# A change to a kernel

A Trainium2 kernel in raw Bass. Each change is traced through the code before it is run; then its result is given, and at the end why.

## The inputs

From the reference program:

~~~python
D_MODEL = 1024
BATCH = 1
SEQ = 256
DEPTH = 2
GRID_W = 64
Q_BLOCK = 128
HEAD_DIM = 64
ROPE_THETA = 10000.0
EPS = 1e-6
NEG_INF = -1e30
A_HEADS = 8
A_KV_HEADS = 2
B_HEADS = 8
B_BRANCHES = ((128, 1), (512, 4), (2048, 16))
NUM_BUCKETS = 32
REL_MAX_DISTANCE = 1024
C_HEADS = 16
C_Q_RANK = 256
C_KV_RANK = 128
C_NOPE_DIM = 64
C_ROPE_DIM = 32
C_V_DIM = 64
D_FF = 4 * D_MODEL
A_Q_W = A_HEADS * HEAD_DIM
A_KV_W = A_KV_HEADS * HEAD_DIM
B_W = B_HEADS * HEAD_DIM
AB_IN_W = A_Q_W + 2 * A_KV_W + 3 * B_W
AB_OUT_IN = A_Q_W + B_W
C_DOWN_W = C_Q_RANK + C_KV_RANK + C_ROPE_DIM
C_QK_DIM = C_NOPE_DIM + C_ROPE_DIM
C_OUT_IN = C_HEADS * C_V_DIM
N_EVEN = (DEPTH + 1) // 2
N_ODD = DEPTH // 2
N_MIXERS = 4
RMS_EPS = 1e-6
D_FF_2 = ((8 * D_MODEL // 3 + 255) // 256) * 256
DA_HEAD_DIM = 64
DA_HEADS = D_MODEL // (2 * DA_HEAD_DIM)
DA_QBLOCK = 128
RT_HEADS = 4
RT_KEY_DIM = D_MODEL // RT_HEADS
RT_VAL_DIM = 2 * RT_KEY_DIM
RT_CHUNK = 128
SG_WIDTH = 3 * D_MODEL
SG_GROUPS = 8
def setup_inputs(seed=0):
    out = dict(first_inputs(seed))
    for name, value in second_inputs(seed + 1).items():
        if name != "x":
            out[name + "_2"] = value
    return out
def setup_inputs(seed=0):
    import zlib
    import numpy as np
    out = dict(_drawn_inputs(seed))
    spreads = {}
    factors = {'norm_mix_g': 4.603,
     'a_q_norm_g': 8.0,
     'a_k_norm_g': 8.0,
     'c_q_norm_g': 8.0,
     'c_kv_norm_g': 4.633,
     'ffn1_norm_2': 3.913,
     'ffn2_norm_2': 5.488,
     'da_q_gain_2': 7.313,
     'da_k_gain_2': 7.709,
     'da_subln_2': 10.739,
     'rt_subln_2': 58.045}
    for name, (base, spread) in spreads.items():
        noise = np.random.default_rng([zlib.crc32(name.encode()), seed]).standard_normal(out[name].shape)
        drawn = base * np.exp(spread * noise) if base else spread * noise
        out[name] = __import__('jax').numpy.asarray(drawn.astype(out[name].dtype))
    for name, factor in factors.items():
        out[name] = (out[name] * factor).astype(out[name].dtype)
    return out
~~~

## The kernel

This version passes the check below. Parts that the changes do not touch are left out, as marked.

~~~python
from contextlib import ExitStack
import math
import numpy as np
import concourse.bass as bass
from concourse import mybir
F32 = mybir.dt.float32
F32R = mybir.dt.float32r
BF16 = mybir.dt.bfloat16
ALU = mybir.AluOpType
ACT = mybir.ActivationFunctionType
AX_X = mybir.AxisListType.X
P = 128
T = 256
TB = T // P
D = 1024
KC = D // P
SLAB = 2048
IN_W = SLAB // KC
OUT_K = SLAB // D
RAW = 6
SPLIT = 3
EPS = 1e-6
WARM = 9
FINAL_Q = 4
HD = 64
A_HEADS, B_HEADS, C_HEADS, DA_HEADS, RT_HEADS = 8, 8, 16, 8, 4
C_NOPE, C_ROPE, C_RANK = 64, 32, 256
C_QK = C_NOPE + C_ROPE
RT_DV = 512
# ... lines 30 to 34 left out
REL = 512
# ... lines 36 to 44 left out
FIRST = {}
# ... lines 46 to 82 left out
C_CNT = C_HOT + REL
C_TAB = C_CNT + REL
C_DEC = C_TAB + 4 * T + TB * T
C_ALL = C_DEC + RT_HEADS * TB * T
KR_TAB = 4 * T + T + P
G_AQ, G_AK, G_CQ, G_CKV, G_DQ, G_DK, G_SUB, G_RT = 0, 1, 2, 4, 5, 6, 7, 8
G_ALL = G_RT + RT_HEADS * RT_DV // P
def after(static, i, step):
    return static if i is None else i * step + static
def program(nc, weights, x, gains, columns, consts, rel_bias, lam, rope_gain, scratch, out):
    with ExitStack() as ctx:
        def sb(name, shape, dt=F32):
            return ctx.enter_context(nc.sbuf_tensor(name, shape, dt))
        def sem(name):
            return ctx.enter_context(nc.semaphore(name))
        raw = sb("raw", [P, RAW, SLAB])
        whi = sb("whi", [P, SPLIT, SLAB], F32R)
        wlo = sb("wlo", [P, SPLIT, SLAB], F32R)
# ... lines 101 to 103 left out
        xh, xl = xhl[:, :, 0, :], xhl[:, :, 1, :]
# ... lines 105 to 107 left out
        big = sb("big", [P, 40 * T])
        gain = sb("gain", [P, D])
        tabs = sb("tabs", [P, 2048])
        cols = sb("cols", [P, G_ALL])
        first_in = sb("first_in", [P, KC + P])
# ... lines 113 to 138 left out
        decay = tabs[:, 0:RT_HEADS * TB * T].rearrange("p (h n) -> p h n", h=RT_HEADS)
        ups = ctx.enter_context(nc.psum_tensor("ups", [P, 4, 512], F32))
        up = [ups[:, k, :] for k in range(4)]
        accs = ctx.enter_context(nc.psum_tensor("accs", [P, 4, 512], F32))
        raw_loaded = [sem(f"raw_loaded{k}") for k in range(RAW)]
# ... lines 144 to 150 stand in the diff
        cols_loaded = sem("cols_loaded")
        lam_loaded = sem("lam_loaded")
        filled = sem("filled")
        acc_ready = sem("acc_ready")
        h_ready = sem("h_ready")
        sum_ready = sem("sum_ready")
        half_ready = sem("half_ready")
        std_ready = sem("std_ready")
        rstd_ready = sem("rstd_ready")
        xn_ready = sem("xn_ready")
        turned = sem("turned")
        xh_ready = sem("xh_ready")
        xl_ready = sem("xl_ready")
        out_stored = sem("out_stored")
        SEMS = {}
        def S(name):
            if name not in SEMS:
                SEMS[name] = sem(name)
# ... lines 169 to 189 stand in the diff
                act.wait_ge(slab_used, after(m - SPLIT + 1, i, RAW))
            nc.scalar.copy(whi[:, m % SPLIT, :], raw[:, m % RAW, :]).then_inc(hi_ready, 1)
        def split_low(dve, m, i=None):
            dve.wait_ge(hi_ready, after(m + 1, i, RAW))
            nc.vector.tensor_tensor(wlo[:, m % SPLIT, :], raw[:, m % RAW, :],
                                    whi[:, m % SPLIT, :].bitcast(F32),
                                    ALU.subtract).then_inc(lo_ready, 1)
        def split_low_half(dve, m, part):
            if part == 0:
                dve.wait_ge(hi_ready, m + 1)
            half = slice(part * SLAB // 2, (part + 1) * SLAB // 2)
# ... lines 201 to 207 left out
        def project_features(n, bank, blocks=(0, 1)):
# ... lines 209 to 224 left out
        def project_wide(n, banks, blocks=(0, 1)):
            for j in blocks:
                bank = banks[j]
# ... lines 228 to 235 left out
        def project_tokens(n, bank, lo=0, hi=IN_W, blocks=range(TB)):
            w = hi - lo
            for t in blocks:
                for k in range(KC):
                    mm = three(bank[:, t * w:(t + 1) * w],
                               xh[:, k, t * P:(t + 1) * P], xl[:, k, t * P:(t + 1) * P],
                               W(whi, n, k, lo, hi), W(wlo, n, k, lo, hi), k == 0, k == KC - 1)
            return mm
        def project_out(n, fh, fl, first=False, last=False, blocks=range(TB), halves=range(2),
                        rows=range(OUT_K)):
# ... lines 246 to 278 left out
        def first_tokens(pe, n, q, bank):
            def part(t, first, low):
                for k in range(first, first + 4):
                    dst = bank[:, t * T:(t + 1) * T]
                    if low:
                        mm = nc.tensor.matmul(dst, xl[:, k, t * P:(t + 1) * P], W(whi, n, k, 0, T), start=False,
                                              stop=k == KC - 1)
                    else:
                        nc.tensor.matmul(dst, xh[:, k, t * P:(t + 1) * P], W(whi, n, k, 0, T), start=k == 0,
                                         stop=False)
                        nc.tensor.matmul(dst, xh[:, k, t * P:(t + 1) * P], W(wlo, n, k, 0, T), start=False,
                                         stop=False)
                return mm if low else None
# ... lines 292 to 294 left out
            pe.wait_ge(xl_ready, 4 * q + 1)
            part(0, 0, True)
            pe.wait_ge(xh_ready, 4 * q + 2)
            part(0, 4, False)
            pe.wait_ge(xl_ready, 4 * q + 2)
            part(0, 4, True)
            turn_part(pe, q, 3)
            pe.wait_ge(xh_ready, 4 * q + 3)
            part(1, 0, False)
            pe.wait_ge(xl_ready, 4 * q + 3)
            part(1, 0, True)
            pe.wait_ge(xh_ready, 4 * q + 4)
# ... lines 307 to 355 stand in the diff
                    bank = accs[:, j, 0:T]
                    for k in range(first, first + 4):
                        if low:
                            mm = nc.tensor.matmul(bank, W(whi, n, k, j * P, (j + 1) * P), xl[:, k, :],
                                                  start=False, stop=k == KC - 1)
                        else:
                            nc.tensor.matmul(bank, W(whi, n, k, j * P, (j + 1) * P), xh[:, k, :],
                                             start=k == 0, stop=False)
                            nc.tensor.matmul(bank, W(wlo, n, k, j * P, (j + 1) * P), xh[:, k, :],
                                             start=False, stop=False)
                return mm if low else None
            pe.wait_ge(lo_ready, n + 1)
# ... lines 368 to 385 left out
        PIECES = ((0, 0, D), (1, 0, D // 2), (1, D // 2, D))
        TOKEN_Q = (2, 5, 8)
        SCALED = {1: 1, 3: 3, 4: 5, 6: 7, 7: 8, 9: 10}
        SCALES = [0, "ab_eps", 1, 2, "c_eps", 3, 5, 6, "eps", 7, 8, 9, "r_eps", 10]
        def tick(r, p):
# ... lines 391 to 397 stand in the diff
            for c in range(4):
                f = (b // 2) * D + (4 * (b % 2) + c) * P
                mm = nc.tensor.transpose(up[b][:, c * P:(c + 1) * P], rows[:, f:f + P], ident)
            mm.then_inc(turned, 1)
        def turn_block(pe, q, t):
            for b in (2 * t, 2 * t + 1):
                turn_part(pe, q, b)
        def square_piece(act, s, p):
            t, lo, hi = PIECES[p]
            act.wait_ge(h_ready, tick(s, p))
            junk = big[:, 32 * T:40 * T]
            nc.scalar.activation(junk[:, t * D + lo:t * D + hi], h[:, t, lo:hi], ACT.Square,
                                 accum_out=ssq[:, p:p + 1]).then_inc(sum_ready, 1)
# ... lines 411 to 419 left out
        def take_high(act, q, parts):
            for b in parts:
                t = b // 2
                act.wait_ge(turned, 4 * q + b + 1)
# ... lines 424 to 433 stand in the diff
                ins.then_inc(xh_ready, 1)
# ... lines 435 to 441 stand in the diff
                                                         first_cols[:, c0 + c:c0 + c + 1], side,
                                                         ALU.mult, ALU.subtract)
                ins.then_inc(xl_ready, 1)
# ... lines 445 to 449 left out
                bring_table(ACT.Sqrt)
            raw_scalar(act, q, s, n)
# ... lines 452 to 468 stand in the diff
                square_piece(act, s, 1)
            take_high(act, q, (0, 1, 2))
            split_high(act, n + 1)
            take_high(act, q, (3,))
            square_piece(act, s, 2)
# ... lines 474 to 508 left out
        def final_stats(dve):
            first, second = FINAL_Q % 2, (FINAL_Q + 1) % 2
# ... lines 511 to 547 left out
        def norm_vector(dve, q, s, n, u=None, factor=1.0):
            if q == 0:
                dve.wait_ge(mats_loaded, 16)
                dve.wait_ge(turned, 1)
                nc.vector.tensor_tensor(xh[:, 0:4, 0:P], up[0][:, :].rearrange("p (c n) -> p c n", c=4),
# ... lines 553 to 564 stand in the diff
            add_piece(dve, u, 0, n, factor)
            gain_piece(dve, q, s, 0)
# ... lines 567 to 663 left out
        def feed_tensor(pe, name, kind, s, i, per):
# ... lines 665 to 673 left out
            else:
                pe.wait_ge(S("feed_hidden_low"), after(FED[name] + g + 1, i, per))
                project_out(n, lambda k: hidh[:, g % per, k, :], lambda k: hidl[:, g % per, k, :],
                            first=g == 0 and i is None).then_inc(slab_used, 1)
# ... lines 678 to 758 left out
        qa, ka, qb, kb_ = area(0, 4), area(4, 1), area(5, 4), area(9, 4)
        va = big[:, 13 * T:14 * T].rearrange("p (t n) -> p t n", t=TB)
        vb = big[:, 14 * T:18 * T].rearrange("p (t n) -> p t n", t=TB)
        toep = big[:, 18 * T:18 * T + B_HEADS * WIN].rearrange("p (h n) -> p h n", h=B_HEADS)
        def half(u):
# ... lines 764 to 767 left out
        n_ab = FIRST["ab_in"]
        n_abo = FIRST["ab_out"]
        HEADS = A_HEADS + B_HEADS
        AB_PAIRS = HEADS // 2
        A_PAIRS = A_HEADS // 2
        rope_rows = tabs[:, T:2 * T]
# ... lines 774 to 798 stand in the diff
        def ab_high(c):
            return hidh[:, c // 2, c % 2, :] if c < 6 else xh[:, c, :]
        def ab_low(c):
            return hidl[:, c // 2, c % 2, :] if c < 6 else xl[:, c, :]
        def ab_features(s):
            return (lambda k: ab_high(2 * s + k)), (lambda k: ab_low(2 * s + k))
        def ab_tensor(pe):
            def piece(s, j):
                n = n_ab + s
                if j == 0:
                    if s in (3, 4):
                        pe.wait_ge(hi_ready, n + 1)
# ... lines 811 to 820 stand in the diff
                    pe.wait_ge(S("ab_taken"), 3)
                if s in (3, 4) and j == 0:
                    high_side(n, ab_bank(s), 0)
                    pe.wait_ge(lo_ready, n + 1)
                    mm = low_side(n, ab_bank(s), 0)
                elif s < 7:
                    mm = project_features(n, ab_bank(s), (j,))
                else:
                    for k in range(4):
                        c = 4 * (s - 7) + k
                        mm = three(vb_bank(j), xh[:, c, j * P:(j + 1) * P], xl[:, c, j * P:(j + 1) * P],
                                   W(whi, n, k, 0, 512, 512), W(wlo, n, k, 0, 512, 512), c == 0, c == KC - 1)
                if j == 1:
                    mm.then_inc(slab_used, 1)
# ... lines 835 to 841 stand in the diff
                tok = tok_view(roped_tok, kind)
                for c in range(GROUPS[kind] // 2):
# ... lines 844 to 847 left out
            def scores(c):
                if c == 0 or c == 2:
                    pe.wait_ge(S("ab_taken"), 2 if c == 0 else 3)
                if c >= A_PAIRS:
                    pe.wait_ge(S("ab_plain"), 2 if c < A_PAIRS + 2 else 4)
# ... lines 853 to 875 left out
            def values(c):
# ... lines 877 to 881 left out
                if c >= 1:
                    pe.wait_ge(S("att_o_low"), c)
                for kb in range(TB):
                    for m in range(2):
                        v = (va[:, kb, 64 * m:64 * m + 64] if c < A_PAIRS
                             else vb[:, kb, 128 * (c - A_PAIRS) + 64 * m:128 * (c - A_PAIRS) + 64 * m + 64])
                        mm = nc.tensor.matmul(value_bank[half(m), 0:T], v, hid[:, m, kb * T:(kb + 1) * T],
                                              start=kb == 0, stop=kb == TB - 1)
                        if kb == TB - 1:
# ... lines 891 to 933 stand in the diff
            scores(7)
            turn(13)
            pe.wait_ge(lo_ready, n_abo + 2)
            pe.wait_ge(S("att_o_low"), 4)
# ... lines 938 to 942 left out
            out_piece(1, blocks=(1,), halves=(1,)).then_inc(slab_used, 1)
            values(7)
            pe.wait_ge(S("att_o_low"), 6)
            last_slabs(pe, n_abo + 2, ab_features(2), ab_features(3), 1,
                       ready=lambda: pe.wait_ge(S("att_o_low"), 8))
        def ab_scalar(act):
            def high(s):
# ... lines 950 to 956 stand in the diff
            def root(i):
                act.wait_ge(S("ab_sums"), i + 1)
                act.wait_ge(S("scale_ready"), SCALES.index("ab_eps") + 1)
                g = GROUPS[KINDS[i]]
                for t in range(TB):
                    ins = nc.scalar.activation(std8[:, i % 2, g * t:g * t + g], sums8[:, i % 2, g * t:g * t + g],
                                               ACT.Sqrt, bias=eps_ab[:, t:t + 1], scale=1.0 / HD)
# ... lines 964 to 971 stand in the diff
                for t in range(TB):
                    ins = nc.scalar.activation(dst[:, t, :], ab_bank(s)[:, t * T + lo:(t + 1) * T], ACT.Copy,
                                               scale=rstd[:, t:t + 1])
                ins.then_inc(S("ab_v"), 1)
            def vb_copy(t):
                if t == 0:
                    act.wait_ge(S("vb_first"), 1)
                else:
                    act.wait_ge(slab_used, n_ab + 9)
                nc.scalar.activation(vb[:, t, :], vb_bank(t), ACT.Copy, scale=rstd[:, t:t + 1]).then_inc(S("ab_v"), 1)
            def exps(u):
# ... lines 983 to 985 left out
                for b in range(TB):
                    dst = prob4[:, u % 4, b * T:(b + 1) * T]
# ... lines 988 to 990 left out
            def turned_copy(u):
# ... lines 992 to 994 left out
                nc.scalar.copy(hid[:, u % 2, :], turn_bank[:, :]).then_inc(S("att_turned_copy"), 1)
            def o_high(c):
                act.wait_ge(S("att_o"), 2 * c + 2)
# ... lines 998 to 1015 stand in the diff
            nc.scalar.copy(row_scale, up[2][:, 0:T]).then_inc(S("row_root"), 1)
            exps(0)
# ... lines 1018 to 1040 left out
        def ab_vector(dve):
            def low(s):
                split_low(dve, n_ab + s)
            def sums(i):
                kind = KINDS[i]
                dve.wait_ge(S("ab_sq"), i + 1)
                g = GROUPS[kind]
                nc.vector.tensor_reduce(sums8[:, i % 2, 0:TB * g],
                                        square_tok[:, 0:TB * g * HD].rearrange("p (g n) -> p g n", n=HD),
                                        AX_X, ALU.add).then_inc(S("ab_sums"), 1)
            def normed(i):
                kind = KINDS[i]
                g = GROUPS[kind]
# ... lines 1054 to 1070 stand in the diff
                cos, sin = (rope_tab[:, at + k, :, :].unsqueeze(2).broadcast_to([P, TB, g, HD]) for k in range(2))
                nc.vector.tensor_tensor(dst, unit, cos, ALU.mult).then_inc(S("ab_turns"), 1)
                h2 = HD // 2
# ... lines 1074 to 1079 left out
            def plain(i):
                s = 3 + i
                at = 2 * (i >= 2)
                dst = (qb, kb_)[i % 2][:, at:at + 2, :]
# ... lines 1084 to 1114 left out
            def o_low(c):
                dve.wait_ge(S("att_o_high"), c + 1)
                nc.vector.tensor_tensor(ab_low(c), value_bank[:, 0:T], ab_high(c).bitcast(F32),
                                        ALU.subtract).then_inc(S("att_o_low"), 1)
            raw_root(dve, 0)
            dve.wait_ge(half_ready, STATS[0] + 3)
# ... lines 1121 to 1141 stand in the diff
                if c == 1:
                    dve.wait_ge(S("rope_ready"), 7)
                    nc.vector.tensor_tensor(roped_tok, roped_tok, cross_tok, ALU.add).then_inc(S("ab_roped"), 1)
# ... lines 1145 to 1179 left out
        def c_tensor(pe):
# ... lines 1181 to 1242 left out
            def out_piece(s, t, half_):
                return project_out(n_co + s, *features(2 * s), first=s == 0, blocks=(t,), halves=(half_,))
# ... lines 1245 to 1340 left out
        def c_scalar(act):
            def gained(dst, src, column):
                return nc.scalar.activation(dst, src, ACT.Copy, scale=cols[:, column:column + 1])
            def root(i):
                act.wait_ge(S("c_sq"), i + 1)
                for t in range(TB):
                    ins = nc.scalar.activation(std8[:, i, t:t + 1], c_sums[:, i, t:t + 1], ACT.Sqrt,
                                               bias=eps_ab[:, t:t + 1], scale=1.0 / (C_RANK if i else P))
                ins.then_inc(S("c_std"), 1)
# ... lines 1350 to 1615 left out
        def da_tensor(pe):
# ... lines 1617 to 1707 left out
            def out_piece(s, **which):
                return project_out(n_do + s, *o_features(s), first=s == 0, **which)
# ... lines 1710 to 1779 left out
        def da_scalar(act):
            def high(s):
                split_high(act, n_d + s)
            def v_copy(r, t):
                if t == 0:
                    act.wait_ge(S("dv_first"), r + 1)
                else:
                    act.wait_ge(slab_used, n_d + 2 * V_ITEM[r] + 2)
                if r == 1:
                    act.wait_ge(S("d_values"), 4)
                act.wait_ge(rstd_ready, ROOTS[6] + 1)
                nc.scalar.activation(vd[:, t, :], item_bank(V_ITEM[r], t), ACT.Copy, scale=rstd[:, t:t + 1]
                                     ).then_inc(S("d_v"), 1)
            def square(p, t):
                if t == 0:
                    act.wait_ge(S("qk_first"), p + 1)
                else:
                    act.wait_ge(slab_used, n_d + 2 * QK_ITEM[p] + 2)
                if p >= 1:
                    act.wait_ge(S("d_sums"), 2 * p + t - 1)
                nc.scalar.activation(sq_tok[:, t, :], qk_rows(p, t), ACT.Square).then_inc(S("d_sq"), 1)
            def root(p, t):
                act.wait_ge(S("d_sums"), 2 * p + t + 1)
                act.wait_ge(S("scale_ready"), SCALES.index("eps") + 1)
                nc.scalar.activation(std8[:, t, :], ssum8[:, t, :], ACT.Sqrt, bias=eps_raw[:, t:t + 1],
                                     scale=1.0 / HD).then_inc(S("d_std"), 1)
# ... lines 1806 to 1810 left out
            def exps(u):
                act.wait_ge(S("d_neg_max"), u + 1)
                for m in range(2):
                    for b in range(TB):
                        piece = probd[:, u % 2, m, span(b)]
                        at = 2 * (u % 2) + m
# ... lines 1817 to 1914 left out
        def da_vector(dve):
            def low(s):
                split_low(dve, n_d + s)
# ... lines 1918 to 1921 left out
            def normed(p, t):
                dve.wait_ge(S("d_std"), 2 * p + t + 1)
                nc.vector.reciprocal(rstd8[:, t, :], std8[:, t, :]).then_inc(S("d_rstd"), 1)
                dve.wait_ge(S("d_rstd"), 2 * p + t + 1)
                if p >= 1:
                    dve.wait_ge(S("d_qk_turned"), 2 * p)
                dst = qk_tok[:, :, t * T:(t + 1) * T].rearrange("p r (g n) -> p r g n", n=HD)
                unit = qk_rows(p, t).rearrange("p (r g n) -> p r g n", r=2, n=HD)
                by = rstd8[:, t, :].rearrange("p (r g) -> p r g", r=2).unsqueeze(3).broadcast_to([P, 2, 4, HD])
                nc.vector.tensor_tensor(dst, unit, by, ALU.mult).then_inc(S("d_normed"), 1)
            def biased(u):
# ... lines 1933 to 1943 left out
                at = slice(2 * (u % 2), 2 * (u % 2) + 2)
                nc.vector.tensor_scalar(nmx[:, at, :], mx[:, at, :], -(HD ** -0.5), None, ALU.mult
                                        ).then_inc(S("d_neg_max"), 1)
            def combined(u):
                at, r, hd = 2 * (u % 2), u // 2, u % 2
# ... lines 1949 to 1956 left out
                for b in range(TB):
                    first = probd[:, u % 2, 0, span(b)]
# ... lines 1959 to 2078 left out
        def pair_of(j):
            first = 0 if j in (0, 1, 3) else 2
# ... lines 2081 to 2092 left out
        def rt_tensor(pe):
# ... lines 2094 to 2141 left out
            def values(u):
# ... lines 2143 to 2146 left out
                for t in range(TB):
                    for kb in range(t + 1):
                        at = kb * T + t * P
# ... lines 2150 to 2152 left out
            def turn_pair(p):
# ... lines 2154 to 2157 left out
                for c in range(2):
                    at = (2 * (p % 2) + c) * P
# ... lines 2160 to 2245 left out
        def rt_vector(dve):
# ... lines 2247 to 2301 left out
            split_low(dve, n_ro + 7)
        def features(c):
            return (lambda k: xh[:, c + k, :]), (lambda k: xl[:, c + k, :])
# ... lines 2305 to 2315 stand in the diff
                for j in range(RAW):
                    sp.wait_ge(lo_ready, i * RAW + (j + 1))
                    sp.dma_start(raw[:, j, :], weights[bass.ds(i * RAW + (RAW + j), 1), :, :].rearrange(
                        "a p n -> p (a n)")).then_inc(raw_loaded[j], 16)
            for n in range((turns + 1) * RAW, SLABS):
                sp.wait_ge(lo_ready, n - RAW + 1)
                sp.dma_start(raw[:, n % RAW, :], weights[n]).then_inc(raw_loaded[n % RAW], 16)
            END_PIECES = PIECES[0:2] + ((1, 512, 768), (1, 768, D))
            for p, (t, lo, hi) in enumerate(END_PIECES):
                sp.wait_ge(h_ready, tick(11, 0) + p)
                sp.dma_start(out[0, t * P:(t + 1) * P, lo:hi], h[:, t, lo:hi]).then_inc(out_stored, 16)
            sp.wait_ge(out_stored, 16 * len(END_PIECES))
        @block.gpsimd
# ... lines 2329 to 2337 stand in the diff
            pool.dma_start(cnt_sb, consts[:, C_CNT:C_CNT + REL]).then_inc(S("rel_loaded"), 16)
            pool.wait_ge(S("rope_rows"), 16)
            pool.wait_ge(S("rope_loaded"), 16)
# ... lines 2341 to 2345 left out
            pool.dma_start(cols[:, :], columns[:, 0:G_ALL]).then_inc(cols_loaded, 16)
            pool.dma_start(lamb[:, :], lam.broadcast_to([P, 4 * HD])).then_inc(lam_loaded, 16)
# ... lines 2348 to 2357 stand in the diff
            for lo in (0, HD // 2):
                nc.gpsimd.tensor_tensor(cross[:, :, :, lo:lo + HD // 2], unit[:, :, :, HD // 2 - lo:HD - lo],
# ... lines 2360 to 2364 left out
            pool.dma_start(tabs[:, 2 * T:C_DEC - C_TAB], consts[:, C_TAB + 2 * T:C_DEC]).then_inc(tabs_loaded, 16)
            for q in range(1, 10):
# ... lines 2367 to 2396 left out
                if q == 6:
                    pool.wait_ge(S("d_slope"), DA_HEADS)
# ... lines 2399 to 2409 stand in the diff
            run_feed(act, "mlp0", "mlp", feed_scalar)
            norm_scalar(act, 2, 2, FIRST["c_in"])
# ... lines 2412 to 2489 left out
def constants():
# ... lines 2491 to 2521 left out
    for b in range(TB):
        width = (b + 1) * P
        gap = (b * P + p)[:, None] - t[None, 0:width]
        at = C_TAB + 4 * T + b * P
        c[:, at:at + width] = np.where(gap >= 0, -gap, -1e30)
        gap = t[None, :] - (b * P + p)[:, None]
        for hd in range(RT_HEADS):
            decay = np.exp(np.maximum(gap, 0) * np.log(1.0 - 2.0 ** (-5.0 - hd))) / 16.0
            at = C_DEC + (hd * TB + b) * T
            c[:, at:at + T] = np.where(gap >= 0, decay, 0.0)
    return c
def in_slabs(w):
    n = w.shape[1] // IN_W
    return w.reshape(KC, P, n, IN_W).transpose(2, 1, 0, 3).reshape(n, P, SLAB)
def row_slabs(w):
    return w.reshape(2, KC // 2, P, 2 * IN_W).transpose(0, 2, 1, 3).reshape(2, P, SLAB)
# ... lines 2538 to 2548 left out
def pack(i):
    a_order = np.arange(A_HEADS).reshape(2, 4).T.reshape(-1)
# ... lines 2551 to 2558 stand in the diff
    def mlp(k):
        return feed_order([in_slabs(i["mlp_w1"][k])], out_slabs(i["mlp_w2"][k]))
    def swi(win, wout):
        return feed_order([in_slabs(win[:, :D_FF2]), in_slabs(win[:, D_FF2:])], out_slabs(wout))
# ... lines 2563 to 2597 left out
    columns = np.stack([twice(i["a_q_norm_g"][0]), twice(i["a_k_norm_g"][0])]
# ... lines 2599 to 2620 left out
~~~

## The check

Each version is built for the chip and then run in the instruction-level simulator with its race detector on. The run must end, and the outputs must be finite and agree with the reference within bounds. A version can fail by a data race, a semaphore race, a deadlock, NaN or inf, wrong values, a read of memory that it has not written, or a refusal by the build. The simulator fills memory that was never written with NaN and refuses most reads of bytes that still belong to an earlier tile.

## Change 1, to the kernel above

~~~diff
--- before.py
+++ after.py
@@ -144,7 +144,7 @@
         hi_ready = sem("hi_ready")
         lo_ready = sem("lo_ready")
         slab_used = sem("slab_used")
-        x_loaded = [sem(f"x_loaded{t}") for t in range(TB)]
+        x_loaded = [sem(f"x_loaded{b}") for b in range(2 * TB)]
         gain_loaded = sem("gain_loaded")
         mats_loaded = sem("mats_loaded")
         tabs_loaded = sem("tabs_loaded")
@@ -169,21 +169,20 @@
             return SEMS[name]
         def W(part, n, k, lo, hi, width=IN_W):
             return part[:, n % SPLIT, k * width + lo:k * width + hi]
-        def first_high(act, part):
-            half = slice(part * SLAB // 2, (part + 1) * SLAB // 2)
+        def half_of(part):
+            return slice(part * SLAB // 2, (part + 1) * SLAB // 2)
+        def first_high(act, m, part):
+            act.wait_ge(S(f"half{m}") if part == 0 else raw_loaded[m], 16)
+            nc.scalar.copy(whi[:, m, half_of(part)], raw[:, m, half_of(part)]
+                           ).then_inc(S(f"half{m}") if part == 0 else hi_ready, 1)
+        def first_low(dve, m, part):
             if part == 0:
-                act.wait_ge(S("first_half"), 16)
+                dve.wait_ge(S(f"half{m}"), 17)
             else:
-                act.wait_ge(raw_loaded[0], 16)
-            nc.scalar.copy(whi[:, 0, half], raw[:, 0, half]).then_inc(S("first_half") if part == 0 else hi_ready, 1)
-        def first_low(dve, part):
-            half = slice(part * SLAB // 2, (part + 1) * SLAB // 2)
-            if part == 0:
-                dve.wait_ge(S("first_half"), 17)
-            else:
-                dve.wait_ge(hi_ready, 1)
-            nc.vector.tensor_tensor(wlo[:, 0, half], raw[:, 0, half], whi[:, 0, half].bitcast(F32),
-                                    ALU.subtract).then_inc(S("first_half") if part == 0 else lo_ready, 1)
+                dve.wait_ge(hi_ready, m + 1)
+            nc.vector.tensor_tensor(wlo[:, m, half_of(part)], raw[:, m, half_of(part)],
+                                    whi[:, m, half_of(part)].bitcast(F32),
+                                    ALU.subtract).then_inc(S(f"half{m}") if part == 0 else lo_ready, 1)
         def split_high(act, m, i=None):
             act.wait_ge(raw_loaded[m % RAW], after(16 * (m // RAW + 1), i, 16))
             if m >= SPLIT:
@@ -307,49 +306,51 @@
             part(1, 4, False)
             pe.wait_ge(xl_ready, 4 * q + 4)
             return part(1, 4, True)
-        def first_block(pe, bank):
-            def part(t, first, sides):
-                for k in range(first, first + 4):
+        def first_queries(pe):
+            def part(m, t, ks, sides, last=False):
+                for k in ks:
                     act, weight = (xl if sides == "lh" else xh), (wlo if sides == "hl" else whi)
-                    mm = nc.tensor.matmul(bank[:, t * T:(t + 1) * T], act[:, k, t * P:(t + 1) * P],
-                                          W(weight, 0, k, 0, T), start=k == 0 and sides == "hh",
-                                          stop=k == KC - 1 and sides == "hl")
+                    mm = nc.tensor.matmul(accs[:, t, :], act[:, 4 * m + k, t * P:(t + 1) * P],
+                                          W(weight, m, k, 0, 2 * IN_W, 2 * IN_W),
+                                          start=m == 0 and k == 0 and sides == "hh", stop=last and k == 3)
                 return mm
-            turn_block(pe, 0, 0)
+            turn_part(pe, 0, 0)
             pe.wait_ge(xh_ready, 1)
-            pe.wait_ge(S("first_half"), 17)
-            part(0, 0, "hh")
+            pe.wait_ge(S("half0"), 17)
+            part(0, 0, (0, 1), "hh")
             pe.wait_ge(xl_ready, 1)
-            part(0, 0, "lh")
-            turn_block(pe, 0, 1)
-            pe.wait_ge(S("first_half"), 18)
-            part(0, 0, "hl")
+            part(0, 0, (0, 1), "lh")
+            turn_part(pe, 0, 2)
+            pe.wait_ge(S("half0"), 18)
+            part(0, 0, (0, 1), "hl")
+            pe.wait_ge(hi_ready, 1)
+            part(0, 0, (2, 3), "hh")
+            part(0, 0, (2, 3), "lh")
+            turn_part(pe, 0, 1)
+            pe.wait_ge(lo_ready, 1)
+            part(0, 0, (2, 3), "hl")
             pe.wait_ge(xh_ready, 2)
-            pe.wait_ge(hi_ready, 1)
-            part(0, 4, "hh")
+            part(0, 1, range(4), "hh")
+            part(0, 1, range(4), "hl")
+            turn_part(pe, 0, 3)
             pe.wait_ge(xl_ready, 2)
-            part(0, 4, "lh")
-            pe.wait_ge(lo_ready, 1)
-            part(0, 4, "hl")
-            for half in range(2):
-                pe.wait_ge(xh_ready, 3 + half)
-                part(1, 4 * half, "hh")
-                pe.wait_ge(xl_ready, 3 + half)
-                part(1, 4 * half, "lh")
-                mm = part(1, 4 * half, "hl")
-            return mm
-        def second_slab(pe, n, bank):
-            for t in range(TB):
-                dst = bank[:, t * T:(t + 1) * T]
-                pe.wait_ge(hi_ready, n + 1)
-                for k in range(KC):
-                    nc.tensor.matmul(dst, xh[:, k, t * P:(t + 1) * P], W(whi, n, k, 0, T), start=k == 0, stop=False)
-                    nc.tensor.matmul(dst, xl[:, k, t * P:(t + 1) * P], W(whi, n, k, 0, T), start=False, stop=False)
-                pe.wait_ge(lo_ready, n + 1)
-                for k in range(KC):
-                    mm = nc.tensor.matmul(dst, xh[:, k, t * P:(t + 1) * P], W(wlo, n, k, 0, T), start=False,
-                                          stop=k == KC - 1)
-            return mm
+            part(0, 1, range(4), "lh").then_inc(slab_used, 1)
+            pe.wait_ge(xh_ready, 3)
+            pe.wait_ge(S("half1"), 17)
+            part(1, 0, (0, 1), "hh")
+            pe.wait_ge(hi_ready, 2)
+            part(1, 0, (2, 3), "hh")
+            pe.wait_ge(xl_ready, 3)
+            part(1, 0, range(4), "lh")
+            pe.wait_ge(S("half1"), 18)
+            part(1, 0, (0, 1), "hl")
+            pe.wait_ge(lo_ready, 2)
+            part(1, 0, (2, 3), "hl", last=True)
+            pe.wait_ge(xh_ready, 4)
+            part(1, 1, range(4), "hh")
+            part(1, 1, range(4), "hl")
+            pe.wait_ge(xl_ready, 4)
+            return part(1, 1, range(4), "lh", last=True)
         def first_wide(pe, n, q):
             def part(first, low):
                 for j in range(2):
@@ -391,7 +392,7 @@
             return 3 * r + p + 1
         def turn_part(pe, q, b):
             if q == 0:
-                pe.wait_ge(x_loaded[b // 2], 16)
+                pe.wait_ge(x_loaded[b], 16)
             else:
                 pe.wait_ge(xn_ready, 3 * q + (1 if b < 2 else b))
             rows = h[:, :, :].rearrange("p t n -> p (t n)") if q == 0 else xn
@@ -424,10 +425,11 @@
                 c = 4 * (b % 2)
                 nc.scalar.copy(xh[:, c:c + 4, t * P:(t + 1) * P],
                                up[b][:, :].rearrange("p (c n) -> p c n", c=4)).then_inc(xh_ready, 1)
+        FIRST_ORDER = (0, 2, 1, 3)
         def first_side(act, parts):
             for b in parts:
                 t, c0 = b // 2, 4 * (b % 2)
-                act.wait_ge(turned, b + 1)
+                act.wait_ge(turned, FIRST_ORDER.index(b) + 1)
                 for c in range(4):
                     ins = nc.scalar.activation(xh[:, c0 + c, t * P:(t + 1) * P], up[b][:, c * P:(c + 1) * P],
                                                ACT.Copy, scale=first_cols[:, c0 + c:c0 + c + 1])
@@ -435,7 +437,7 @@
         def first_rest(dve, parts):
             for b in parts:
                 t, c0 = b // 2, 4 * (b % 2)
-                dve.wait_ge(xh_ready, b + 1)
+                dve.wait_ge(xh_ready, FIRST_ORDER.index(b) + 1)
                 for c in range(4):
                     side = xh[:, c0 + c, t * P:(t + 1) * P].bitcast(F32)
                     ins = nc.vector.scalar_tensor_tensor(xl[:, c0 + c, t * P:(t + 1) * P], up[b][:, c * P:(c + 1) * P],
@@ -452,17 +454,20 @@
         def raw_scalar(act, q, s, n):
             if q == 0:
                 act.wait_ge(mats_loaded, 16)
-                first_high(act, 0)
+                first_high(act, 0, 0)
+                first_high(act, 0, 1)
                 act.wait_ge(xh_ready, 1)
-                first_side(act, (1,))
-                first_high(act, 1)
-                first_side(act, (2, 3))
-                split_high(act, n + 1)
-                for t in range(TB):
-                    act.wait_ge(x_loaded[t], 16)
+                first_side(act, (2, 1, 3))
+                first_high(act, 1, 0)
+                first_high(act, 1, 1)
+                act.dma_start(tabs[:, 0:T], consts[:, C_TAB:C_TAB + T]).then_inc(S("rope_loaded"), 16)
+                for b in range(2 * TB):
+                    act.wait_ge(x_loaded[b], 16)
                 act.sem_inc(h_ready, len(PIECES))
-                for p in range(len(PIECES)):
-                    square_piece(act, s, p)
+                square_piece(act, s, 0)
+                split_high(act, n + 2)
+                square_piece(act, s, 1)
+                square_piece(act, s, 2)
                 return
             else:
                 square_piece(act, s, 0)
@@ -553,12 +558,13 @@
                                         first_cols[:, 0:4].unsqueeze(2).broadcast_to([P, 4, P]), ALU.mult
                                         ).then_inc(xh_ready, 1)
                 first_rest(dve, (0,))
-                first_low(dve, 0)
-                first_rest(dve, (1,))
-                first_low(dve, 1)
-                first_rest(dve, (2, 3))
+                first_low(dve, 0, 0)
+                first_low(dve, 0, 1)
+                first_rest(dve, (2, 1, 3))
                 dve.sem_inc(xn_ready, len(PIECES))
-                split_low(dve, n + 1)
+                first_low(dve, 1, 0)
+                first_low(dve, 1, 1)
+                split_low(dve, n + 2)
                 raw_stats(dve, s)
                 return
             split_low(dve, n)
@@ -774,25 +780,31 @@
         rope_angle = tabs[:, 0:T].rearrange("p (k t n) -> p k t n", k=2, t=TB)
         rope_tab = big[:, 30 * T:32 * T].rearrange("p (k t n) -> p k t n", k=4, t=TB)
         square_tok, unit_tok = big[:, 32 * T:34 * T], big[:, 34 * T:36 * T]
+        late_unit_tok = big[:, 18 * T:20 * T]
         roped_tok = big[:, 36 * T:38 * T]
         cross_tok = big[:, 38 * T:40 * T]
         eps_ab = sb("eps_ab", [P, TB])
         sums8 = sb("sums8", [P, 2, 8])
         GROUPS = {"k": 2, "q0": 4, "q1": 4}
-        KINDS = ("k", "q0", "q1")
+        KINDS = ("q0", "q1", "k")
+        TURNS = ("q0", "k", "q1")
+        KIND_SLABS = (2, 2, 3)
         def ab_bank(s):
             return accs[:, s % 3, :]
         def vb_bank(t):
             return accs[:, 1 + 2 * t, :]
         def kind_bank(kind):
-            s = KINDS.index(kind)
-            w = GROUPS[kind] * HD
-            return ab_bank(s).rearrange("p (t n) -> p t n", t=TB)[:, :, 0:w]
+            if kind == "k":
+                return ab_bank(2).rearrange("p (t n) -> p t n", t=TB)[:, :, 0:GROUPS[kind] * HD]
+            at = T * (kind == "q1")
+            return accs[:, 0:TB, at:at + T]
         def tok_view(tile, kind):
             w = GROUPS[kind] * HD
             return tile[:, 0:TB * w].rearrange("p (t n) -> p t n", t=TB)
         def by_head(ap):
             return ap.rearrange("p t (h n) -> p t h n", n=HD)
+        def unit_of(kind):
+            return by_head(tok_view(late_unit_tok if kind == "q1" else unit_tok, kind))
         def head_bank(u):
             return up[u % 2]
         turn_bank, value_bank = up[2], up[3]
@@ -811,10 +823,10 @@
                     else:
                         pe.wait_ge(lo_ready, n + 1)
                     if s == 3:
-                        pe.wait_ge(S("ab_normed"), 1)
+                        pe.wait_ge(S("ab_normed"), 2)
+                    elif s == 5:
+                        pe.wait_ge(S("ab_normed"), 3)
                         pe.wait_ge(S("ab_v"), 1)
-                    elif s in (4, 5):
-                        pe.wait_ge(S("ab_normed"), s - 2)
                     elif s in (6, 7):
                         pe.wait_ge(S("ab_plain"), s - 5)
                 elif s == 7:
@@ -835,7 +847,7 @@
                 elif s == 8:
                     mm.then_inc(S("vb_first"), 1)
             def turn_kind(i):
-                kind = KINDS[i]
+                kind = TURNS[i]
                 pe.wait_ge(S("ab_roped"), i + 1)
                 if i >= 1:
                     pe.wait_ge(S("ab_taken"), i)
@@ -891,43 +903,44 @@
                             mm.then_inc(S("att_o"), 1)
             def out_piece(s, **which):
                 return project_out(n_abo + s, *ab_features(s), first=s == 0, **which)
-            first_block(pe, ab_bank(0)).then_inc(slab_used, 1)
-            second_slab(pe, n_ab + 1, ab_bank(1)).then_inc(slab_used, 1)
+            first_queries(pe).then_inc(slab_used, 1)
+            pe.wait_ge(lo_ready, n_ab + 3)
+            project_tokens(n_ab + 2, ab_bank(2), blocks=(0,))
             table_tensor(pe)
             pe.wait_ge(rstd_ready, ROOTS[0] + 1)
             for t in range(TB):
                 mm = spread(up[2][:, t * P:(t + 1) * P], rstd[:, t:t + 1])
             mm.then_inc(S("row_spread"), 1)
-            pe.wait_ge(lo_ready, n_ab + 3)
-            project_tokens(n_ab + 2, ab_bank(2), blocks=(0,))
+            project_tokens(n_ab + 2, ab_bank(2), blocks=(1,)).then_inc(slab_used, 1)
             turn_kind(0)
-            project_tokens(n_ab + 2, ab_bank(2), blocks=(1,)).then_inc(slab_used, 1)
+            piece(3, 0)
             turn_kind(1)
-            piece(3, 0)
+            piece(3, 1)
             scores(0)
-            piece(3, 1)
+            piece(4, 0)
             pe.wait_ge(S("row_root"), 1)
             turn(0)
             for c in range(1, 6):
                 scores(c)
                 turn(2 * c - 1)
-                piece(3 + c, 0)
+                piece(3 + c, 1)
                 if c == 1:
                     values(0)
                     turn_kind(2)
-                piece(3 + c, 1)
-                if c == 5:
+                if c < 5:
+                    piece(4 + c, 0)
+                else:
+                    pe.wait_ge(lo_ready, n_abo + 1)
+                    pe.wait_ge(S("ab_plain"), 4)
+                    pe.wait_ge(S("att_o_low"), 2)
+                    out_piece(0, blocks=(0,), halves=(0,))
                     scores(6)
                 if c >= 2:
                     values(c - 1)
                 turn(2 * c)
-            pe.wait_ge(lo_ready, n_abo + 1)
-            pe.wait_ge(S("ab_plain"), 4)
             pe.wait_ge(S("ab_v"), 3)
-            pe.wait_ge(S("att_o_low"), 2)
-            out_piece(0, blocks=(0,), halves=(0,))
+            out_piece(0, blocks=(0,), halves=(1,))
             turn(11)
-            out_piece(0, blocks=(0,), halves=(1,))
             out_piece(0, blocks=(1,)).then_inc(slab_used, 1)
             values(5)
             turn(12)
@@ -950,7 +963,7 @@
                 split_high(act, n_ab + s)
             def square(i):
                 kind = KINDS[i]
-                act.wait_ge(slab_used, n_ab + i + 1)
+                act.wait_ge(slab_used, n_ab + KIND_SLABS[i])
                 if i >= 1:
                     act.wait_ge(S("ab_sums"), i)
                 nc.scalar.activation(tok_view(square_tok, kind), kind_bank(kind), ACT.Square).then_inc(S("ab_sq"), 1)
@@ -964,8 +977,8 @@
                 ins.then_inc(S("ab_std"), 1)
             def take(i):
                 act.wait_ge(S("ab_turned"), i + 1)
-                dst = ka[:, 0, :] if i == 0 else qa[:, 2 * i - 2:2 * i, :].rearrange("p c n -> p (c n)")
-                nc.scalar.copy(dst, accs[:, 3, 0:T if i == 0 else 2 * T]).then_inc(S("ab_taken"), 1)
+                dst = ka[:, 0, :] if i == 1 else qa[:, i:i + 2, :].rearrange("p c n -> p (c n)")
+                nc.scalar.copy(dst, accs[:, 3, 0:T if i == 1 else 2 * T]).then_inc(S("ab_taken"), 1)
             def v_copy(s, dst, lo):
                 act.wait_ge(slab_used, n_ab + s + 1)
                 act.wait_ge(rstd_ready, ROOTS[0] + 1)
@@ -998,18 +1011,17 @@
                 nc.scalar.copy(ab_high(c), value_bank[:, 0:T]).then_inc(S("att_o_high"), 1)
             raw_root_scalar(act, 0)
             square(0)
-            high(2)
-            v_copy(0, va, P)
             root(0)
             square(1)
             high(3)
             root(1)
             high(4)
+            square(2)
             take(0)
-            square(2)
+            root(2)
+            v_copy(2, va, P)
+            high(5)
             take(1)
-            high(5)
-            root(2)
             bring_table(ACT.Exp)
             act.wait_ge(S("row_spread"), 1)
             act.wait_ge(S("rel_sum"), 1)
@@ -1054,17 +1066,16 @@
                 dve.wait_ge(S("ab_std"), i + 1)
                 nc.vector.reciprocal(rstd8[:, i % 2, 0:TB * g], std8[:, i % 2, 0:TB * g]).then_inc(S("ab_rstd"), 1)
                 dve.wait_ge(S("ab_rstd"), i + 1)
-                unit = by_head(tok_view(unit_tok, kind))
+                unit = unit_of(kind)
                 scale = rstd8[:, i % 2, 0:TB * g].rearrange("p (t h) -> p t h", t=TB).unsqueeze(3).broadcast_to(
                     [P, TB, g, HD])
                 nc.vector.tensor_tensor(unit, by_head(kind_bank(kind)), scale, ALU.mult).then_inc(S("ab_normed"), 1)
             def roped(i):
-                normed(i)
-                kind = KINDS[i]
+                kind = TURNS[i]
                 g = GROUPS[kind]
                 w = g * HD
-                unit, cross, dst = (by_head(tok_view(tile, kind)) for tile in (unit_tok, cross_tok, roped_tok))
-                dve.wait_ge(S("ab_normed"), i + 1)
+                unit, (cross, dst) = unit_of(kind), (by_head(tok_view(tile, kind)) for tile in (cross_tok, roped_tok))
+                dve.wait_ge(S("ab_normed"), KINDS.index(kind) + 1)
                 if i >= 1:
                     dve.wait_ge(S("ab_turned"), i)
                 at = 2 * (kind == "k")
@@ -1121,21 +1132,22 @@
             nc.vector.tensor_scalar(eps_ab[:, :], mean_eps[:, 0, :], EPS, None, ALU.mult
                                     ).then_inc(S("scale_ready"), 1)
             sums(0)
-            low(2)
+            normed(0)
             sums(1)
             dve.wait_ge(S("rope_ready"), 4)
             roped(0)
-            roped(1)
+            normed(1)
             low(3)
             sums(2)
+            normed(2)
+            roped(1)
+            low(4)
             dve.wait_ge(S("rel_loaded"), 48)
             table_vector(dve)
             front(0)
             front(1)
-            normed(2)
             back(0)
             back(1)
-            low(4)
             for c in range(1, 8):
                 front(2 * c)
                 front(2 * c + 1)
@@ -2305,11 +2317,16 @@
         block = ctx.enter_context(nc.Block())
         @block.sync
         def _(sp):
-            sp.dma_start(h[:, 0, :], x[0, 0:P, :]).then_inc(x_loaded[0], 16)
-            sp.dma_start(raw[:, 0, 0:SLAB // 2], weights[0][:, 0:SLAB // 2]).then_inc(S("first_half"), 16)
-            sp.dma_start(h[:, 1, :], x[0, P:T, :]).then_inc(x_loaded[1], 16)
+            lower, upper = slice(0, D // 2), slice(D // 2, D)
+            sp.dma_start(first_in[:, :], columns[:, G_ALL:G_ALL + KC + P]).then_inc(mats_loaded, 16)
+            sp.dma_start(raw[:, 0, 0:SLAB // 2], weights[0][:, 0:SLAB // 2]).then_inc(S("half0"), 16)
+            sp.dma_start(h[:, 1, lower], x[0, P:T, lower]).then_inc(x_loaded[2], 16)
             sp.dma_start(raw[:, 0, SLAB // 2:SLAB], weights[0][:, SLAB // 2:SLAB]).then_inc(raw_loaded[0], 16)
-            for n in range(1, RAW):
+            sp.dma_start(h[:, 0, upper], x[0, 0:P, upper]).then_inc(x_loaded[1], 16)
+            sp.dma_start(h[:, 1, upper], x[0, P:T, upper]).then_inc(x_loaded[3], 16)
+            sp.dma_start(raw[:, 1, 0:SLAB // 2], weights[1][:, 0:SLAB // 2]).then_inc(S("half1"), 16)
+            sp.dma_start(raw[:, 1, SLAB // 2:SLAB], weights[1][:, SLAB // 2:SLAB]).then_inc(raw_loaded[1], 16)
+            for n in range(2, RAW):
                 sp.dma_start(raw[:, n, :], weights[n]).then_inc(raw_loaded[n], 16)
             turns = SLABS // RAW - 1
             with sp.Fori(0, turns) as i:
@@ -2329,9 +2346,9 @@
         def _(pool):
             nc.gpsimd.memset(zero[:, :], 0.0).then_inc(filled, 1)
             nc.gpsimd.memset(eps[:, :], EPS).then_inc(filled, 1)
-            pool.wait_ge(x_loaded[0], 16)
+            pool.wait_ge(S("half1"), 16)
             pool.dma_start(rope_rows[:, :], rope_gain.broadcast_to([P, 4 * HD])).then_inc(S("rope_rows"), 16)
-            pool.wait_ge(x_loaded[1], 16)
+            pool.wait_ge(raw_loaded[1], 16)
             pool.dma_start(rel_sb[:, :].rearrange("p (c h) -> p c h", h=B_HEADS),
                            rel_bias.unsqueeze(1).broadcast_to([NB, COPIES, B_HEADS])).then_inc(S("rel_loaded"), 16)
             pool.dma_start(hot_sb, consts[0:NB, C_HOT:C_HOT + REL]).then_inc(S("rel_loaded"), 16)
@@ -2348,10 +2365,10 @@
             pool.wait_ge(S("rel_sum"), 1)
             spread_to = bass.AP(scratch.tensor, 0, [[REL, P], [COPIES * B_HEADS * REL, B_HEADS], [1, REL]])
             pool.dma_start(spread_to, tab_sb.unsqueeze(1).broadcast_to([P, B_HEADS, REL])).then_inc(S("rel_stored"), 16)
-            unit, cross, dst = (by_head(tok_view(tile, "q1")) for tile in (unit_tok, cross_tok, roped_tok))
+            unit, (cross, dst) = unit_of("q1"), (by_head(tok_view(tile, "q1")) for tile in (cross_tok, roped_tok))
             cos, sin = (rope_tab[:, k, :, :].unsqueeze(2).broadcast_to([P, TB, 4, HD]) for k in range(2))
             pool.wait_ge(S("rope_ready"), 4)
-            pool.wait_ge(S("ab_normed"), 3)
+            pool.wait_ge(S("ab_normed"), 2)
             pool.wait_ge(S("ab_turned"), 2)
             pool.wait_ge(S("att_probs"), 2 * TB)
             nc.gpsimd.tensor_tensor(dst, unit, cos, ALU.mult).then_inc(S("rope_ready"), 1)
@@ -2399,11 +2416,9 @@
                     pool.dma_start(tabs[:, :], consts[:, C_DEC:C_ALL]).then_inc(S("decay_loaded"), 16)
         @block.scalar
         def _(act):
-            act.dma_start(first_in[:, :], columns[:, G_ALL:G_ALL + KC + P]).then_inc(mats_loaded, 16)
+            act.dma_start(h[:, 0, 0:D // 2], x[0, 0:P, 0:D // 2]).then_inc(x_loaded[0], 16)
             act.wait_ge(filled, 2)
             bring_table(ACT.Sqrt)
-            act.wait_ge(x_loaded[0], 16)
-            act.dma_start(tabs[:, 0:T], consts[:, C_TAB:C_TAB + T]).then_inc(S("rope_loaded"), 16)
             raw_scalar(act, 0, 0, FIRST["ab_in"])
             ab_scalar(act)
             norm_scalar(act, 1, 1, FIRST["mlp0"])
@@ -2551,8 +2566,8 @@
     slabs = []
     w = i["ab_w_in"][0]
     wq = w[:, 0:512].reshape(D, A_HEADS, HD)[:, a_order].reshape(D, 512)
-    part = list(in_slabs(np.concatenate([wq, w[:, 512:]], axis=1)))
-    slabs += [part[k] for k in (2, 0, 1, 3, 5, 4, 6)] + list(row_slabs(w[:, 1792:2304]))
+    part = list(in_slabs(w[:, 512:1792]))
+    slabs += [*row_slabs(wq), *(part[k] for k in (0, 1, 3, 2, 4)), *row_slabs(w[:, 1792:2304])]
     w = i["ab_w_out"][0]
     wa = w[0:512].reshape(A_HEADS, HD, D)[a_order].reshape(512, D)
     slabs += list(out_slabs(np.concatenate([wa, w[512:]], axis=0)))
~~~

### Trace

1. Hunks in order.
 - `x_loaded` grows from two to four semaphores, one per half row block.
 - `first_high`/`first_low` take `m` and use `S("half0")`, `S("half1")`, `hi_ready`, `lo_ready`.
 - `first_block` and `second_slab` become `first_queries`, which writes `accs[:, t, :]` (banks 0 and 1) at 512 columns from slabs 0 and 1.
 - The transposes run in order 0, 2, 1, 3 (`FIRST_ORDER`), with counts on `turned`, `xh_ready`, `xl_ready`.
 - `raw_scalar` and the vector side split slabs 0 and 1 by halves, then slab 2. ACT issues the rope DMA.
 - `KINDS`, `TURNS`, `kind_bank` and `late_unit_tok` (`big[:, 18T:20T]`) change.
 - The bank waits in `piece`, the PE/ACT/DVE schedules, `take`, the SP loads, the pool waits and the slab order in `pack` change.

2. Packing. `row_slabs(wq)` gives slabs 0 and 1 as `[P, 4, 512]`, rows 0-511 and 512-1023. `w[:, 512:1792]` is 1280 wide, five slabs, and order 0, 1, 3, 2, 4 equals the old 2, 3, 5, 4, 6. Two row slabs end it, so the count stays 9. In `first_queries`, `act[:, 4 * m + k, ...]` meets `W(weight, m, k, 0, 512, 512)`, the same row block. A half slab is 1024 elements, k = 0, 1, as the parts `(0, 1)` and `(2, 3)` assume. It agrees.

3. Do the counts follow the new transpose order? `turned` reaches 1, 2, 3, 4 for b = 0, 2, 1, 3. `first_side(act, (2, 1, 3))` waits 2, 3, 4, and `first_rest` waits `xh_ready` 1, 2, 3, 4. DVE makes `xh_ready` 1, and ACT waits for that before adding. PE uses t=1 of slab 0 after `xh_ready` 2 (b=2), slab 1 with t=0 after 3 (b=1), slab 1 with t=1 after 4 (b=3). The low sides match. `turn_part` waits `x_loaded[b]`, and SP and ACT load exactly quarter b under it.

4. Half semaphores. `half0`: DMA to 16, ACT at >=16 makes 17, DVE at >=17 makes 18. PE waits 17 for `whi`, 18 for `wlo`. `hi_ready` is 1, 2, 3 for slabs 0, 1, 2, and `lo_ready` likewise. `raw[:, 0]` is reloaded after `lo_ready` 1, which follows both DVE halves in the strict FIFO that the Trainium skill (PSUM page) gives VectorE, and DVE itself waited for ACT. Slab 3 overwrites weight slot 0 after `slab_used` 1, attached to the final `"lh"` part of slab 0.

5. Accumulation. Each of banks 0 and 1 has one `start=True`, at m=0, k=0, `"hh"`, covering all 512 columns. Later products add. The Trainium skill (PSUM page) says a first matmul clears the bits of its whole bank; there is no second start in either bank. The stops fall on the last `"hl"` for t=0 and the last `"lh"` for t=1. 512 FP32 columns are exactly one bank.

6. Are banks reused too early? Slab 3 goes to bank 0 after `ab_normed` 2, both query kinds; slab 4 goes to bank 1 later on PE. Slab 5 takes bank 2 after `ab_normed` 3 and `ab_v` 1. Slab 6 takes bank 0 after `ab_plain` 1. Slab 7 takes banks 1 and 3 after `ab_plain` 2 and `ab_taken` 3. The first output half waits `ab_plain` 4, the second waits `ab_v` 3. These close.

7. Do ACT and DVE meet in one bank? ACT runs `root(0)` then `square(1)`, which waits only `slab_used` 2 and `ab_sums` 1, and reads `accs[:, 0:2, 256:512]`. DVE's `normed(0)` starts at `ab_std` 1 and reads `accs[:, 0:2, 0:256]`. Nothing orders these two reads. Likewise `v_copy(2, va, P)` after `root(2)` can read bank 2 beside `normed(2)`. The old `v_copy` stood before `root(0)`, hence before that read. The Trainium skill (PSUM page) says read against read on one bank and quadrant also collides on silicon. There is no write in either pair, so there is no ordinary data race. Whether the simulator flags read against read is not settled by any printed line. This stays open as a real hazard.

8. Rope tiles. DVE order is `normed(0)`, `sums(1)`, `roped(0)`, `normed(1)`, `low(3)`, `sums(2)`, `normed(2)`, `roped(1)`. `normed(2)` overwrites `unit_tok` with k after `roped(0)` has read q0 on the same engine. q1 goes to `late_unit_tok`, so k does not destroy it. Pool waits `ab_normed` 2, the q1 count in `KINDS`, and `ab_turned` 2 before reusing `roped_tok`. `take` maps 0 to `qa[0:2]`, 1 to `ka`, 2 to `qa[2:4]`, as `TURNS` does. `scores(0)` at `ab_taken` 2 has q0 and k.

9. Does `late_unit_tok` clash? `toep` starts at `18 * T`, so its load covers these bytes. The pool order prints the scratch store, then the q1 rope reads; the toep load is in lines left out. If it follows with a wait on the rope results it is safe. The printed lines do not show an overlap in time.

10. Early deadlock check. ACT: `square(0)`, `root(0)` (`ab_sums` 1), `square(1)`, `high(3)` (`slab_used` 1), `root(1)`, `high(4)` (`slab_used` 2), `square(2)` (`slab_used` 3), `take(0)`. PE reaches `slab_used` 3 before `turn_kind(0)`, which needs `ab_roped` 1 from `roped(0)`, ahead of `sums(2)`. `piece(3, 0)` needs `lo_ready` 4 and `ab_normed` 2, both before `sums(2)` on DVE. `roped(1)` waits `ab_turned` 1, then `turn_kind(1)` follows and `take(1)` after. `piece(4, 0)` needs `low(4)`, now ahead of `table_vector`. No cycle.

11. Loop. c=1: `piece(4, 1)`, `values(0)`, `turn_kind(2)`, `piece(5, 0)`. The last needs `low(5)` before `scores(2)` is issued; a middle trip c=3 needs `low(7)` and `ab_plain` 2 before `scores(4)`; c=5 needs slab 9 low and `ab_plain` 4 before `scores(6)`. The places of `low` and `plain` in the DVE loop are left out. `scores(4)` and `scores(6)` ask for `ab_plain` 2 and 4 as well, later on PE. `piece(6, 0)` at c=2 asks for `ab_plain` 1, whose slab 3 is finished before the loop. The slab each `low` needs has its slot free by then: slab 5 wants `slab_used` 3, slab 9 wants 7. No cycle is visible.

12. Pool waits `half1` at 16, which only the DMA can first reach, then `raw_loaded[1]` at 16. The rope DMA is issued by ACT before the pool needs `rope_loaded`. `h_ready` is raised after all four `x_loaded` waits, so `square_piece` reads loaded rows.

13. Forecast: every printed count, bank release and weight index closes. The riskiest new access is the DVE read of q0 beside the ACT square of q1 in banks 0 and 1; as data it is closed by `pe.wait_ge(S("ab_normed"), 2)`, which keeps the next write away, while the read-read collision is a possible fault only. Second is `late_unit_tok` under `toep`. The version more likely passes; a bank conflict or race is the main alternative.

Verdict before the run: it passes the check (chance of passing: 64 in 100).

### Result

The version failed with a data race.

~~~text
PsumBankConflict: PSUM bank conflict (core 0): DVE READ(accs) and the earlier Activation READ(accs) both use PSUM bank 4, partitions 0-31, and nothing orders them: the earlier instruction is Activation instruction #28 and engine DVE is only synchronized with Activation instructions through #27.
Prior Instruction I-285 : ACT Activation wait:S[ab_sums]>=1 out=[dt.float32@big_set+8192:[[10240, 128], [1, 512]]] in=[dt.float32@accs_set+256:[[2048, 128], [512, 2], [1, 256]], 0, 1, 0] func=ActivationFunctionType.Square  update:S[ab_sq]++1
Current Instruction I-1968 : DVE TensorTensor wait:S[ab_rstd]>=1 out=[dt.float32@big_set+8704:[[10240, 128], [1, 512]]] in=[dt.float32@accs_set:[[2048, 128], [512, 2], [1, 256]], dt.float32@rstd8_set:[[16, 128], [1, 8], [0, 64]]] op=AluOpType.mult  update:S[ab_normed]++1
~~~

## Trying a fix

Step 7 found it: Activation instruction #28 is `square(1)` on columns 256:512, and the DVE TensorTensor is `normed(0)` on columns 0:256. `square(1)` must wait for `ab_normed` 1. The step's twin, `v_copy(2, va, P)` beside `normed(2)`, moves before `root(2)`, whose `ab_std` 3 then orders it.

~~~diff
--- before.py
+++ after.py
@@ -1013,4 +1013,5 @@
             square(0)
             root(0)
+            act.wait_ge(S("ab_normed"), 1)
             square(1)
             high(3)
@@ -1019,6 +1020,6 @@
             square(2)
             take(0)
+            v_copy(2, va, P)
             root(2)
-            v_copy(2, va, P)
             high(5)
             take(1)
~~~

`normed(0)` needs only `ab_std` 1 from `root(0)`, so the new wait closes no cycle, and `normed(1)` still follows `square(1)` through `ab_std` 2. `v_copy` needs slab 2 and the early `rstd`, both present before `root(2)`. The risk left is a fault that the first one hid, above all `late_unit_tok` under `toep`, whose load is in left-out lines. Chance of passing: 70 in 100.

The patched version passed the check.

The run confirms that the patched version passes the check, on the simulator only and not on a chip. The wait cures the fault and gives up the overlap of `square(1)` with `normed(0)`. Another place to mend is the order on ACT: `square(1)` before `root(0)`, both waiting for `ab_sums` 1, would be covered by `ab_std` 1. The move of `v_copy` was not run alone, so the run does not prove the need for it.

## Why change 1 failed

The rule, stated by the message and by the Trainium skill (PSUM page), is that no two engines may use one bank and quadrant at once, reads and disjoint columns included. There it is `PSUM_COLLISION`, with mostly wrong data for readers, so a chip is exposed as well when the reads overlap. Before the change each kind had its own bank through `ab_bank(s)`.

The trace in hindsight. Step 7 wrote "Nothing orders these two reads" and kept the pair open as a real hazard, doubting only whether the simulator flags read against read. The message settles that doubt: it reports the unordered pair as a PSUM bank conflict. The false step is 13, which called the collision "a possible fault only" and forecast a pass; a missing order needs no unlucky schedule to be reported.

Step 6 checked reuse by writers only, which left the shared readers of banks 0 and 1 to step 7. Step 9's doubt about `toep` and `late_unit_tok` concerns lines that the patched version keeps, and its run reported no fault there.

To carry over. When a change puts two operands into one PSUM bank, or moves or reorders an access to a bank, list every pair of accesses by different engines that share a bank and a quadrant, two readers of separate columns included, and find what orders each pair.
